# A change to a kernel

A Trainium2 kernel in raw Bass. Each change is traced through the code before it is run; then its result is given, and at the end why.

## The inputs

From the reference program:

~~~python
D_MODEL = 2048
BATCH = 1
SEQ = 256
DEPTH = 2
CHUNK = 64
N_MIXERS = 2
N_ATTN_LAYERS = (DEPTH + 1) // 2
N_SGU_LAYERS = DEPTH // 2
HEAD_DIM = 64
N_HEADS = D_MODEL // HEAD_DIM
N_KV_HEADS = 4
GROUP = N_HEADS // N_KV_HEADS
Q_WIDTH = N_HEADS * HEAD_DIM
KV_WIDTH = N_KV_HEADS * HEAD_DIM
QKV_WIDTH = Q_WIDTH + 2 * KV_WIDTH
WINDOW = 128
WINDOW_CHUNKS = WINDOW // CHUNK
BAND = WINDOW_CHUNKS * CHUNK
ROT_DIM = HEAD_DIM // 4
ROPE_THETA = 500000.0
NEG_INF = -1e30
SGU_BLOCK = 128
SGU_WIDTH = D_MODEL
SGU_GROUPS = 8
SGU_GROUP_DIM = SGU_WIDTH // SGU_GROUPS
D_FF = 4 * D_MODEL
NORM_EPS = 1e-6
POS_OFFSET_MAX = 65536
kernel_name = "hybrid_swa_sink_gmlp_trunk"
_drawn_inputs = setup_inputs
def setup_inputs(seed: int = 0) -> dict:
    key = jax.random.key(seed)
    ks = jax.random.split(key, 16)
    f32 = jnp.float32
    x = jax.random.normal(ks[0], (BATCH, SEQ, D_MODEL), f32)
    offsets = jax.random.randint(ks[1], (BATCH, 1), 0, POS_OFFSET_MAX, dtype=jnp.int32)
    positions = offsets + jnp.arange(SEQ, dtype=jnp.int32)[None, :]
    norm_gains = 1.0 + 0.05 * jax.random.normal(ks[2], (DEPTH, 4, D_MODEL), f32)
    attn_w_qkv = jax.random.normal(ks[3], (N_ATTN_LAYERS, D_MODEL, QKV_WIDTH), f32) * D_MODEL ** -0.5
    attn_w_o = jax.random.normal(ks[4], (N_ATTN_LAYERS, Q_WIDTH, D_MODEL), f32) * Q_WIDTH ** -0.5
    attn_sinks = jax.random.normal(ks[5], (N_ATTN_LAYERS, N_HEADS), f32)
    sgu_w_in = jax.random.normal(ks[6], (N_SGU_LAYERS, D_MODEL, 2 * SGU_WIDTH), f32) * D_MODEL ** -0.5
    sgu_ln_g = 1.0 + 0.05 * jax.random.normal(ks[7], (N_SGU_LAYERS, SGU_WIDTH), f32)
    sgu_ln_b = 0.02 * jax.random.normal(ks[8], (N_SGU_LAYERS, SGU_WIDTH), f32)
    sgu_w_s = jax.random.normal(ks[9], (N_SGU_LAYERS, SGU_GROUPS, SGU_BLOCK, SGU_BLOCK), f32) * SGU_BLOCK ** -0.5
    sgu_b_s = 0.1 * jax.random.normal(ks[10], (N_SGU_LAYERS, SGU_GROUPS, SGU_BLOCK), f32)
    sgu_w_out = jax.random.normal(ks[11], (N_SGU_LAYERS, SGU_WIDTH, D_MODEL), f32) * SGU_WIDTH ** -0.5
    mlp_w_up = jax.random.normal(ks[12], (DEPTH, D_MODEL, D_FF), f32) * D_MODEL ** -0.5
    mlp_w_down = jax.random.normal(ks[13], (DEPTH, D_FF, D_MODEL), f32) * D_FF ** -0.5
    return {"x": x, "positions": positions, "norm_gains": norm_gains,
            "attn_w_qkv": attn_w_qkv, "attn_w_o": attn_w_o, "attn_sinks": attn_sinks,
            "sgu_w_in": sgu_w_in, "sgu_ln_g": sgu_ln_g, "sgu_ln_b": sgu_ln_b,
            "sgu_w_s": sgu_w_s, "sgu_b_s": sgu_b_s, "sgu_w_out": sgu_w_out,
            "mlp_w_up": mlp_w_up, "mlp_w_down": mlp_w_down}
def setup_inputs(seed=0):
    import zlib
    import numpy as np
    out = dict(_drawn_inputs(seed))
    spreads = {}
    factors = {'attn_sinks': 6.809, 'sgu_ln_b': 5.769}
    for name, (base, spread) in spreads.items():
        noise = np.random.default_rng([zlib.crc32(name.encode()), seed]).standard_normal(out[name].shape)
        drawn = base * np.exp(spread * noise) if base else spread * noise
        out[name] = __import__('jax').numpy.asarray(drawn.astype(out[name].dtype))
    for name, factor in factors.items():
        out[name] = (out[name] * factor).astype(out[name].dtype)
    return out
~~~

## The kernel

This version passes the check below. Parts that the changes do not touch are left out, as marked.

~~~python
import math
from contextlib import ExitStack, contextmanager
import numpy as np
import concourse.bass as bass
from concourse import mybir
F32 = mybir.dt.float32
F32R = mybir.dt.float32r
I32 = mybir.dt.int32
ALU = mybir.AluOpType
ACT = mybir.ActivationFunctionType
AX_X = mybir.AxisListType.X
P = 128
SEQ = 256
TOK = SEQ // P
D = 2048
KB = D // P
COL = 512
NB = D // COL
SLAB_KB = 2
SLAB = SLAB_KB * COL
# ... lines 21 to 25 left out
HEADS, HD, KVH = 32, 64, 4
GROUP = HEADS // KVH
PAIRED = GROUP // 2
CHUNK = 64
BANDS = 4
BAND = P // BANDS
ROT = HD // 4
# ... lines 33 to 37 left out
SCALE = 1.0 / math.sqrt(HD)
# ... lines 39 to 43 left out
B_KV, B_Q, B_WO = 0, 1, 5
# ... lines 45 to 59 left out
class Chain:
    def __init__(self, eng, sem):
        self.eng, self.sem, self.n = eng, sem, 0
    def link(self, ins):
        self.n = self.n + 1
        ins.then_inc(self.sem, 1)
        self.eng.wait_ge(self.sem, self.n)
    @contextmanager
    def loop(self, start, end, links):
        before = self.n
        with self.eng.Fori(start, end) as i:
            self.n = (i - start) * links + before
            yield i
        self.n = before + (end - start) * links
def trunk(nc, x, x_first_in, x_cols, pos_cols, gains, w_qkv, w_o, sinks, w_in, ln_g, ln_b, w_s_turned, b_s_cols, w_out,
          w_up, w_down, out):
    ctx = ExitStack()
    with ctx:
        def sb(name, shape, dt=F32):
            return ctx.enter_context(nc.sbuf_tensor(name, shape, dt))
        def bank(name):
            return ctx.enter_context(nc.psum_tensor(name, [P, COL], F32))
        def sem(name):
            return ctx.enter_context(nc.semaphore(name))
        h = sb("h", [P, TOK, D])
        y = sb("y", [P, TOK, D])
        a_hi = sb("a_hi", [P, KB, SEQ], F32R)
        a_lo = sb("a_lo", [P, KB, SEQ], F32R)
        b_hi = sb("b_hi", [P, KB, SEQ], F32R)
        b_lo = sb("b_lo", [P, KB, SEQ], F32R)
# ... lines 90 to 92 left out
        gain = sb("gain", [P, D])
        s = sb("s", [P, TOK, COL])
        work = sb("work", [P, 3072])
        ident = sb("ident", [P, P])
        x_first = sb("x_first", [P, SEQ + 8 * KB])
        warm = sb("warm", [P, 1])
# ... lines 99 to 116 left out
        neg_sink = sb("neg_sink", [P, KVH, 2, 2])
        mx = sb("mx", [P, 2, PAIRED])
        neg_max = sb("neg_max", [P, 2, PAIRED])
        sink_arg = sb("sink_arg", [P, 2, PAIRED])
        sink_exp = sb("sink_exp", [P, 2, PAIRED])
        p_sum = sb("p_sum", [P, 2, PAIRED])
        den = sb("den", [P, 2, PAIRED])
        r_den = sb("r_den", [P, 2, PAIRED])
        stats = sb("stats", [P, TOK, NB, 6])
        moments = sb("moments", [P, TOK, 2])
        yf = y[:, :, :].rearrange("p t n -> p (t n)")
        xT = yf[:, :].rearrange("p (k n) -> p k n", k=KB)
        gain_cols = x_first[:, SEQ:SEQ + 8 * KB]
# ... lines 130 to 144 stand in the diff
        wsT = work[:, D:D + SG * P].rearrange("p (g n) -> p g n", g=SG)
        acc = [bank("acc0"), bank("acc1")]
        tb = [bank("t0"), bank("t1")]
        scores = ctx.enter_context(nc.psum_tensor("scores", [P, 2, COL], F32))
        sc = [scores[:, 0, :], scores[:, 1, :]]
        ob = [bank("o0"), bank("o1")]
        sums_of = [acc, sc]
        junk = a_hi[:, KB - 2:KB, :].rearrange("p k n -> p (k n)")
        last_sum = ob
        x_landed = [sem(f"x_landed{i}") for i in range(len(X_PARTS))]
        h_landed = [sem(f"h_landed{i}") for i in range(len(H_PARTS))]
        part_landed = [sem(f"part_landed{i}") for i in range(HALVED)]
# ... lines 157 to 183 left out
        y_scaled = sem("y_scaled")
        norm_sum = sem("norm_sum")
        norm_mean = sem("norm_mean")
        norm_root = sem("norm_root")
        norm_done = sem("norm_done")
        angles_made = sem("angles_made")
        sincos_made = sem("sincos_made")
        qkv_evac = sem("qkv_evac")
        rotated = sem("rotated")
        kt_filled = sem("kt_filled")
        kt_copied = sem("kt_copied")
        q_turned_made = [sem(f"q_turned_made{t}") for t in range(TOK)]
# ... lines 196 to 203 stand in the diff
        probs_made = sem("probs_made")
        pt_filled = sem("pt_filled")
        pt_copied = sem("pt_copied")
        o_filled = sem("o_filled")
        o_hi = sem("o_hi")
        o_lo = sem("o_lo")
        ws_masked = sem("ws_masked")
        normed = sem("normed")
        gates_made = sem("gates_made")
        gates_ready = sem("gates_ready")
        gated = sem("gated")
        out_ready = sem("out_ready")
        dve_chain = sem("dve_chain")
        block = ctx.enter_context(nc.Block())
        def at_least(eng, sem_, value):
            if not isinstance(value, int) or value > 0:
# ... lines 220 to 231 left out
        def keys(c):
            return (CHUNK, 0) if c == 0 else (2 * CHUNK, (c - 1) * CHUNK)
# ... lines 234 to 237 left out
        def _(sp):
# ... lines 239 to 244 left out
            def load_half(kb):
                i, k = kb // SLAB_KB, kb % SLAB_KB
                sp.dma_start(w_raw[:, i, k * COL:(k + 1) * COL], w_qkv[0][kb * P:(kb + 1) * P, D:D + COL]
# ... lines 248 to 252 left out
            def load_block(blk, w, col, kb0=0, slabs=range(2 * PAIRS)):
                rows = w.rearrange("(k p) n -> p k n", p=P)
                for i in slabs:
                    at_least(sp, lo_made, blk * (2 * PAIRS) + (i + 1 - RAW_SLOTS))
                    src = rows[:, bass.ds(kb0 + i * SLAB_KB, SLAB_KB), bass.ds(col, COL)]
                    sp.dma_start(w_raw[:, i % RAW_SLOTS, :].rearrange("p (k n) -> p k n", k=SLAB_KB), src
                                 ).then_inc(slab_landed[i % RAW_SLOTS], 16)
            def load_mlp(base, layer):
                for q0, q1 in ((0, 1), (1, QUARTERS)):
                    with sp.Fori(q0, q1) as q:
                        with sp.Fori(0, NB) as j:
                            load_block(q * (2 * NB) + j + base, w_up[layer], q * D + j * COL)
                        with sp.Fori(0, NB) as j:
                            load_block(q * (2 * NB) + j + (base + NB), w_down[layer], j * COL, q * KB)
# ... lines 267 to 275 left out
            load_block(B_Q, w_qkv[0], 0, slabs=[0])
            load_h(0)
            load_block(B_Q, w_qkv[0], 0, slabs=[1])
            for n in range(1, len(H_PARTS)):
                load_h(n)
            load_block(B_Q, w_qkv[0], 0, slabs=range(2, 2 * PAIRS))
            def load_slabs(blk, slabs):
                w, col = (w_qkv[0], (blk - B_Q) * COL) if blk < B_WO else (w_o[0], (blk - B_WO) * COL)
                load_block(blk, w, col, slabs=slabs)
            def move_q(g, t):
                sp.wait_ge(q_turned_made[t], g + 1)
                for i in range(BANDS):
                    sp.dma_start(qT[:, t, i, :, :].rearrange("p h n -> p (h n)"),
                                 q_turned[i * BAND:(i + 1) * BAND, t, :].rearrange("p (j n) -> p j n", j=P // BAND)
                                 ).then_inc(q_moved[t], 16)
            def move_p(g, half):
                sp.wait_ge(p_turned_made, g * 2 + (half + 1))
                for i in range(BANDS):
                    sp.dma_start(p_moved[half][:, i, :, :, :].rearrange("p b m n -> p (b m n)"),
# ... lines 295 to 302 stand in the diff
                blk = B_Q + 2 + g
                load_slabs(blk, [2, 3])
# ... lines 305 to 312 stand in the diff
                load_slabs(blk + 1, [1])
            load_slabs(B_WO + 1, range(2, 2 * PAIRS))
            with sp.Fori(2, NB) as j:
                load_block(j + B_WO, w_o[0], j * COL)
            load_mlp(B_MLP0, 0)
            with sp.Fori(0, NB) as j:
                load_block(j + B_V, w_in[0], j * COL + D)
            with sp.Fori(0, NB) as j:
                load_block(j + B_U, w_in[0], j * COL)
            with sp.Fori(0, NB) as j:
                load_block(j + B_OUT, w_out[0], j * COL)
            load_mlp(B_MLP1, 1)
            for n in range(UNITS):
                t, c = n // NB, n % NB
                f = slice(c * COL, (c + 1) * COL)
                sp.wait_ge(out_ready, n + 1)
                sp.dma_start(out[0, t * P:(t + 1) * P, f], h[:, t, f]).then_inc(out_stored, 16)
            sp.wait_ge(out_stored, 16 * UNITS)
        @block.gpsimd
        def _(pool):
            nc.gpsimd.memset(ident[:, :], 0.0).then_inc(consts_made, 1)
            pool.wait_ge(consts_made, 1)
            nc.gpsimd.affine_select(out=ident[:, :], in_=ident[:, :], compare_op=ALU.not_equal, fill=1.0,
                                    base=0, pattern=[[-1, P]], channel_multiplier=1).then_inc(consts_made, 1)
            for i in range(HALF):
                f = float(np.float32(THETA) ** np.float32(-2.0 * i / ROT))
                nc.gpsimd.memset(freq[:, i:i + 1], f).then_inc(consts_made, 1)
            nc.gpsimd.memset(work[:, 0:COL].rearrange("p (m n) -> p m n", m=PAIRED)[:, :, CHUNK:P], 0.0
                             ).then_inc(consts_made, 1)
            def load_row(n, dst, row):
                pool.dma_start(dst, row.partition_broadcast(P)).then_inc(row_landed[n], 16)
            pool.wait_ge(pt_filled, 2)
            load_row(0, gain[:, :], gains[0, 1])
            pool.dma_start(bs_cols[:, :], b_s_cols).then_inc(bs_landed, 16)
            pool.wait_ge(y_scaled, 2 * NB)
            load_row(1, gain[:, :], gains[0, 3])
            nc.gpsimd.memset(wsT[CHUNK:P, :, 0:CHUNK], 0.0).then_inc(ws_masked, 1)
            pool.dma_start(wsT[0:CHUNK, :, :], w_s_turned[0:CHUNK]).then_inc(ws_landed, 16)
            pool.dma_start(wsT[CHUNK:P, :, CHUNK:P], w_s_turned[CHUNK:P, :, CHUNK:P]).then_inc(ws_landed, 16)
            pool.wait_ge(b_ready, up_index(0, QUARTERS, 0))
            load_row(3, lnb, ln_b[0])
            pool.wait_ge(y_scaled, 4 * NB)
            pool.wait_ge(h_ready, 2 * UNITS)
            pool.wait_ge(half_done, B_V + 1)
            load_row(2, gain[:, :], ln_g[0])
            pool.wait_ge(normed, 2 * NB)
            load_row(4, gain[:, :], gains[1, 1])
            pool.wait_ge(y_scaled, 6 * NB)
            load_row(5, gain[:, :], gains[1, 3])
        @block.tensor
        def _(pe):
            def multiply_slab(blk, act_hi, act_lo, i, t, bank=acc, back=2, parts=range(SLAB_KB), more=False, held=False):
                if i == 0 and not (isinstance(blk, int) and blk <= B_Q):
# ... lines 366 to 368 left out
                for k in parts:
                    kb = i * SLAB_KB + k
                    tok = slice(t * P, (t + 1) * P)
                    col = slice(k * COL, (k + 1) * COL)
# ... lines 373 to 387 left out
            def transpose_unit(n, use0):
# ... lines 389 to 391 left out
                for k in range(4):
                    f = (4 * pair + k) * P
                    last = nc.tensor.transpose(tb[n % 2][:, k * P:(k + 1) * P], h[:, t, f:f + P], ident[:, :])
# ... lines 395 to 410 left out
            def kv_block():
                tok = [slice(t * P, (t + 1) * P) for t in range(TOK)]
                for kb in range(KB - SLAB_KB):
                    i, k = kb // SLAB_KB, kb % SLAB_KB
                    halved = i < HALVED and k == 0
                    w1, w2 = (w[:, i, k * COL:(k + 1) * COL] for w in (w_hi, w_lo))
# ... lines 417 to 440 left out
            h_base = [0]
            def plain_block(blk, x_hi, x_lo, hooks=None, between=None, j=0, back=2, bank=None, more=False, held=False):
                for pair in range(PAIRS):
                    for half in range(TOK):
                        multiply(blk, x_hi, x_lo, pair, half, (between or {}).get((pair, half)), j, back, bank, more, held)
                        for step in (hooks or {}).get((pair, half), ()):
                            step()
            def first_down(blk, index):
                for pair in range(PAIRS):
                    pe.wait_ge(b_ready, index(pair + 1))
                    for half in range(TOK):
# ... lines 452 to 460 stand in the diff
                    for a in range(2):
                        for e in range(2):
                            row = slice(e * HD, (e + 1) * HD)
# ... lines 464 to 470 stand in the diff
                for i in (1, 0):
                    nk, _ = keys(2 * half + i)
                    for m in range(PAIRED):
# ... lines 474 to 480 stand in the diff
                    for e in range(2):
                        if moved:
                            p = p_moved[half][0:nk, :, i, 2 * e:2 * e + 2, :].rearrange("p h a n -> p h (a n)")
                        else:
# ... lines 485 to 515 stand in the diff
                    if isinstance(q, int):
                        if first:
                            first_block(blk, use0)
                        else:
                            plain_block(blk, a_hi, a_lo)
                        for j in range(1, NB):
                            plain_block(blk + j, a_hi, a_lo, j=j)
                    else:
                        with pe.Fori(0, NB // 2) as j:
                            for odd in range(2):
                                plain_block(j * 2 + (blk + odd), a_hi, a_lo, j=odd)
                    first_down(blk + NB, lambda j: b_index(layer, q, j))
# ... lines 528 to 534 left out
                with pe.Fori(1, QUARTERS - 1) as q:
                    quarter(q, q * (2 * NB) + base, False)
                quarter(QUARTERS - 1, base + (QUARTERS - 1) * 2 * NB, False, then, True)
            pe.wait_ge(zeros_made, 1)
            idle_products(8)
            kv_block()
            def transpose_k(t):
                pe.wait_ge(consts_made, 2)
                pe.wait_ge(rotated, 1)
                for g in range(KVH):
                    last = nc.tensor.transpose(tb[t][:, g * P:(g + 1) * P], k_sb[:, t, g * P:(g + 1) * P],
                                               ident[:, :])
# ... lines 547 to 553 stand in the diff
            for j in range(1, NB - 1):
                plain_block(j + B_WO, b_hi, b_lo, j=j)
            last_block(B_WO + NB - 1, 0)
            mlp(B_MLP0, 0, 0, T_V)
            first_block(B_V, T_V)
            for j in range(1, NB):
                plain_block(j + B_V, a_hi, a_lo, j=j)
            def gate(c):
                for t in range(TOK):
                    pe.wait_ge(normed, 2 * c + t + 1)
                    at_least(pe, gates_ready, 2 * (c - 1) + t + 1)
                    for i in range(2):
# ... lines 566 to 584 left out
        def _(act):
# ... lines 586 to 593 left out
            def split_next(blk, *slabs):
                for i in slabs:
                    if not (isinstance(blk, int) and blk == BLOCKS - 1 and i + 2 * LEAD >= 2 * PAIRS):
                        split_slab(*slab_ahead(blk, i))
# ... lines 598 to 607 left out
            def turned_to_b(n, j):
                act.wait_ge(s_turned, n + 1)
                nc.scalar.activation(b_hi[:, bass.ds(j * 4, 4), :], sT, ACT.Copy).then_inc(b_hi_made, 1)
# ... lines 611 to 625 left out
            def kv_block(evac):
                def raw_x(kb):
                    return x_first[:, 0:SEQ] if kb == 0 else xT[:, kb, :]
# ... lines 629 to 631 left out
                def split_half(kb):
                    i, k = kb // SLAB_KB, kb % SLAB_KB
                    col = slice(k * COL, (k + 1) * COL)
# ... lines 635 to 658 left out
                evac(0)
                evac(1)
                split_next(B_KV, 5, 6)
            def first_block(blk, use0, norm, evac):
# ... lines 663 to 684 left out
                evac(0)
                split_ahead(blk, 2)
                evac(1)
# ... lines 688 to 698 left out
            def square_y(blk, j, t, n):
                act.wait_ge(acc_free, blk * 2 + (t + 1))
                at_least(act, y_squared, j * TOK + (n + t))
                nc.scalar.activation(junk, y[:, t, bass.ds(j * COL, COL)], ACT.Square,
                                     accum_out=ssq[:, t, bass.ds(j, 1)]).then_inc(y_squared, 1)
# ... lines 704 to 719 left out
            def mlp(base, layer, use0, n, then):
# ... lines 721 to 729 left out
                def quarter(q, blk, first, last):
# ... lines 731 to 755 left out
                    if last:
                        with act.Fori(1, NB - 1) as j:
                            product_to_y(blk + NB, j, n)
                        last_block(blk + 2 * NB - 1, n, then)
                    else:
                        with act.Fori(1, NB) as j:
                            product_to_y(blk + NB, j)
                quarter(0, base, True, False)
                with act.Fori(1, QUARTERS - 1) as q:
                    quarter(q, q * (2 * NB) + base, False, False)
                quarter(QUARTERS - 1, base + (QUARTERS - 1) * 2 * NB, False, True)
            for k in range(SLAB_KB):
                act.dma_start(w_raw[:, 0, k * COL:(k + 1) * COL], w_qkv[0][k * P:(k + 1) * P, D:D + COL]
                              ).then_inc(slab_landed[0] if k else part_landed[0], 16)
            act.wait_ge(consts_made, 2)
            nc.scalar.activation(warm[:, :], ident[:, 0:1], ACT.Sqrt)
            def kv_evac(t):
                product_done(act, B_KV, t)
                once = sc[t][:, 0:256].rearrange("p (g d) -> p g d", g=KVH)
                nc.scalar.activation(k_sb[:, t, :].rearrange("p (g e d) -> p g e d", g=KVH, e=2),
                                     once.unsqueeze(2).to_broadcast([P, KVH, 2, HD]), ACT.Copy,
                                     scale=r_in[:, t:t + 1]).then_inc(qkv_evac, 1)
                nc.scalar.activation(v_band[:, 2 * t, :], sc[t][:, 256:512], ACT.Copy, scale=r_in[:, t:t + 1]
# ... lines 779 to 785 left out
            split_ahead(B_Q, 0)
            split_ahead(B_Q, 1)
            for t in range(TOK):
                act.wait_ge(kt_filled, t + 1)
                nc.scalar.activation(kT[:, :, t * P:(t + 1) * P],
                                     tb[t][:, :].rearrange("p (g n) -> p g n", g=KVH), ACT.Copy
                                     ).then_inc(kt_copied, 1)
                split_next(B_Q, 4 + t)
            split_next(B_Q, 6)
            q_evac(B_Q, 0)
            q_evac(B_Q, 1)
            split_next(B_Q, 7)
            def exponentials(g, half):
                act.wait_ge(max_made, g * 2 + (half + 1))
                for i in range(2):
# ... lines 801 to 808 stand in the diff
            def copy_pT(g, half):
                act.wait_ge(pt_filled, half + 1)
                for i in range(2):
                    nk, _ = keys(2 * half + i)
                    last = nc.scalar.activation(pT[half][0:nk, i, :], tb[i][0:nk, :], ACT.Copy)
                last.then_inc(pt_copied, 1)
            def split_o(g, half):
                act.wait_ge(o_filled, g * 2 + (half + 1))
                for i in range(2):
                    c = 2 * half + i
                    last = nc.scalar.activation(b_hi[:, bass.ds(g * PAIRED, PAIRED), c * CHUNK:(c + 1) * CHUNK],
                                                ob[half][:, i * 256:i * 256 + 256].rearrange(
# ... lines 821 to 846 stand in the diff
                square_y(B_WO, 0, t, 0)
            nc.scalar.activation(warm[:, :], ident[:, 0:1], ACT.Sqrt)
            with act.Fori(1, NB - 1) as j:
                product_to_y(B_WO, j, 0)
            last_block(B_WO + NB - 1, 0, (0, 2))
            mlp(B_MLP0, 0, 0, 2 * NB, (T_V, 4))
            def v_tile(j, t):
                read_out(j + B_V, t, y[:, t, j * COL:(j + 1) * COL], ACT.Gelu_apprx_tanh, j).then_inc(acc_free, 1)
            def v_evac(j):
                for t in range(TOK):
                    v_tile(j, t)
# ... lines 858 to 884 left out
            nc.scalar.activation(warm[:, :], ident[:, 0:1], ACT.Sqrt)
            with act.Fori(1, NB - 1) as j:
# ... lines 887 to 890 left out
        def _(dve):
            chain = Chain(dve, dve_chain)
            link = chain.link
# ... lines 894 to 901 left out
            def split_next(blk, *slabs):
                for i in slabs:
                    if not (isinstance(blk, int) and blk == BLOCKS - 1 and i + 2 * LEAD >= 2 * PAIRS):
                        split_slab(*slab_ahead(blk, i))
# ... lines 906 to 931 left out
            def low_of_b(n, j):
                dve.wait_ge(b_hi_made, n + 1)
                at = (slice(None), bass.ds(j * 4, 4))
# ... lines 935 to 938 left out
            def update_h(n, done=h_ready):
                pair, t = UNIT[n]
                f = slice(pair * COL, (pair + 1) * COL)
# ... lines 942 to 952 left out
            def kv_block():
                def low_of_x(kb):
                    dve.wait_ge(x_hi, kb + 1)
                    nc.vector.scalar_tensor_tensor(
                        out=a_lo[:, kb, :], in0=x_first[:, 0:SEQ] if kb == 0 else xT[:, kb, :],
                        scalar=gain_cols[:, kb:kb + 1],
                        in1=a_hi[:, kb, :].bitcast(F32), op0=ALU.mult, op1=ALU.subtract).then_inc(x_lo, 1)
                def split_half(kb):
                    i, k = kb // SLAB_KB, kb % SLAB_KB
                    col = slice(k * COL, (k + 1) * COL)
# ... lines 963 to 976 left out
                link(nc.vector.tensor_tensor(sum_sq[:, :], pre_ssq[:, 0, :], pre_ssq[:, 1, :], ALU.add))
# ... lines 978 to 980 left out
            def first_block(blk, use0, norm):
# ... lines 982 to 997 left out
                link(nc.vector.tensor_tensor(sum_sq[:, :], pre_ssq[:, 0, :], pre_ssq[:, 1, :], ALU.add))
# ... lines 999 to 1003 left out
            def tile_to_y(blk, j, add, t):
                dst = y[:, t, bass.ds(j * COL, COL)]
# ... lines 1006 to 1018 left out
            def scale_y(j, t, n):
                dst = y[:, t, bass.ds(j * COL, COL)]
                dve.wait_ge(y_squared, j * TOK + (n + t + 1))
                nc.vector.tensor_tensor(dst, dst, gain[:, bass.ds(j * COL, COL)], ALU.mult).then_inc(y_scaled, 1)
            def scale_to_s(t, n):
                dve.wait_ge(y_squared, n + 2 * (NB - 1) + t + 1)
                nc.vector.tensor_tensor(s[:, t, :], last_sum[t][:, :], gain[:, D - COL:D], ALU.mult
# ... lines 1026 to 1033 left out
            def finish_y(blk0, add, n, then=None):
# ... lines 1035 to 1040 left out
                link(nc.vector.tensor_reduce(sum_sq[:, :], ssq[:, :, 0:NB - 1], AX_X, ALU.add))
# ... lines 1042 to 1058 left out
            def mlp(base, layer, use0, n, then):
# ... lines 1060 to 1062 left out
                def quarter(q, blk, first, last):
# ... lines 1064 to 1074 left out
                    with dve.Fori(2 if first else 1, NB) as j:
# ... lines 1076 to 1094 left out
                with dve.Fori(1, QUARTERS - 1) as q:
# ... lines 1096 to 1098 left out
            def rotary_angles():
                dve.wait_ge(pos_landed, 16)
                link(nc.vector.tensor_copy(pos_f[:, :], pos_i[:, :]))
# ... lines 1102 to 1104 left out
                link(last)
                for i in range(2):
                    last = nc.vector.tensor_scalar(turns[:, i], ang[:, :, :], 1.0 / TWO_PI, 0.25 * i, ALU.mult, ALU.add)
                link(last)
                link(nc.vector.tensor_scalar(turns[:, :, :, :], turns[:, :, :, :], ROUNDER, None, ALU.add))
                link(nc.vector.tensor_scalar(turns[:, :, :, :], turns[:, :, :, :], ROUNDER, None, ALU.subtract))
                for n, part in enumerate((PI_1, PI_2, PI_3)):
# ... lines 1112 to 1115 left out
                    link(last)
                link(nc.vector.tensor_scalar(red[:, 1], red[:, 1], math.pi / 2, None, ALU.add))
# ... lines 1118 to 1121 left out
            def rotate(x, tiles, heads):
                t1, t2 = x[:, :, :, 0:HALF], x[:, :, :, HALF:ROT]
                n = tiles.stop - tiles.start
                sin, cos = (sincos[:, i, tiles].unsqueeze(2).to_broadcast([P, n, heads, HALF]) for i in range(2))
                part = [rot[:, i, tiles, 0:heads, :] for i in range(4)]
                nc.vector.tensor_tensor(part[0], t1, cos, ALU.mult)
                nc.vector.tensor_tensor(part[1], t2, sin, ALU.mult)
                nc.vector.tensor_tensor(part[2], t2, cos, ALU.mult)
                link(nc.vector.tensor_tensor(part[3], t1, sin, ALU.mult))
                nc.vector.tensor_tensor(t1, part[0], part[1], ALU.subtract)
                nc.vector.tensor_tensor(t2, part[2], part[3], ALU.add).then_inc(rotated, 1)
            dve.wait_ge(sincos_made, 1)
            dve.wait_ge(qkv_evac, 2)
            rotate(k_sb.rearrange("p t (h d) -> p t h d", h=GROUP), slice(0, TOK), GROUP)
            split_next(B_KV, 7)
# ... lines 1137 to 1146 stand in the diff
            def turn_q(t, before):
                dve.wait_ge(rotated, before + (t + 1))
                nc.vector.transpose(q_turned[:, t, :].rearrange("p (j h n) -> p j h n", j=P // BAND, h=PAIRED),
                                    s[:, t, :].rearrange("p (h r j) -> p j h r", h=PAIRED, r=BAND)
                                    ).then_inc(q_turned_made[t], 1)
# ... lines 1152 to 1158 stand in the diff
                sink = sink_rows[rows, :].rearrange("p (g h e) -> p h g e", g=KVH, h=PAIRED)[:, hp]
# ... lines 1160 to 1176 stand in the diff
                    rows = scores[:, :, 2 * i * P:(2 * i + 2) * P].rearrange("p e (a n) -> p e a n", a=2)[:, :, :, 0:nk]
                    last = nc.vector.tensor_reduce(mx[:, i, :].rearrange("p (e a) -> p e a", e=2), rows, AX_X, ALU.max)
                link(last)
                link(nc.vector.scalar_tensor_tensor(out=neg_max[:, :, :], in0=mx[:, :, :], scalar=-SCALE,
                                                    in1=sink, op0=ALU.mult, op1=ALU.min))
                nc.vector.tensor_tensor(sink_arg[:, :, :], neg_max[:, :, :], sink, ALU.subtract
                                        ).then_inc(max_made, 1)
            def normalise(g, half):
                dve.wait_ge(exp_made, g * 2 + (half + 1))
                link(nc.vector.tensor_tensor(den[:, :, :], p_sum[:, :, :], sink_exp[:, :, :], ALU.add))
# ... lines 1187 to 1202 stand in the diff
                for i in range(2):
                    c = 2 * half + i
                    at = (slice(None), bass.ds(g * PAIRED, PAIRED), slice(c * CHUNK, (c + 1) * CHUNK))
# ... lines 1206 to 1236 stand in the diff
                    split_next(blk, 4)
                    split_o(g, 0)
# ... lines 1239 to 1247 stand in the diff
            dve.wait_ge(row_landed[0], 16)
            for t in range(TOK):
                scale_y(0, t, 0)
            finish_y(B_WO, False, 0, (0, 2))
            mlp(B_MLP0, 0, 0, 2 * NB, (T_V, 4))
            first_block(B_V, T_V, 4)
            def v_stats(j):
                for t in range(TOK):
                    dve.wait_ge(acc_free, j * 2 + (2 * B_V + t + 1))
                    nc.vector.bn_stats(stats[:, t, bass.ds(j, 1), :].rearrange("p a n -> p (a n)"),
                                       y[:, t, bass.ds(j * COL, COL)]).then_inc(dve_chain, 1)
                    chain.n = chain.n + 1
            v_stats(0)
            with chain.loop(1, NB - 1, TOK) as j:
# ... lines 1262 to 1267 left out
            dve.wait_ge(dve_chain, chain.n)
            for t in range(TOK):
                last = nc.vector.bn_aggr(moments[:, t, :], stats[:, t].rearrange("p j n -> p (j n)"))
            link(last)
# ... lines 1272 to 1279 left out
            def layer_norm(c):
                f = slice(c * COL, (c + 1) * COL)
                for t in range(TOK):
                    last = nc.vector.scalar_tensor_tensor(out=y[:, t, f], in0=y[:, t, f], scalar=moments[:, t, 0:1],
                                                          in1=gain[:, f], op0=ALU.subtract, op1=ALU.mult)
                link(last)
# ... lines 1286 to 1296 left out
            def apply_gates(j):
                for t in range(TOK):
                    dve.wait_ge(acc_free, j * 2 + (2 * B_U + t + 1))
                    nc.vector.tensor_tensor(s[:, t, :], s[:, t, :], y[:, t, bass.ds(j * COL, COL)], ALU.mult
# ... lines 1301 to 1309 left out
            with dve.Fori(1, NB) as j:
# ... lines 1311 to 1325 left out
def kernel(**inputs):
# ... lines 1327 to 1329 left out
    sent = {
        "x": x,
        "x_first": np.concatenate([x[0].T[0:P], gains.reshape(8 * KB, P).T], axis=1),
        "x_cols": x[0].T.reshape(KB, P, SEQ).transpose(1, 0, 2),
# ... lines 1334 to 1357 left out
~~~

## The check

Each version is built for the chip and then run in the instruction-level simulator with its race detector on. The run must end, and the outputs must be finite and agree with the reference within bounds. A version can fail by a data race, a semaphore race, a deadlock, NaN or inf, wrong values, a read of memory that it has not written, or a refusal by the build. The simulator fills memory that was never written with NaN and refuses most reads of bytes that still belong to an earlier tile. The race detector takes semaphore waits and drains, with what follows from them, as order. Queue order serves between TensorE's matmuls and transposes, except in the row-tile case below; on another engine it does not order a compute instruction's write after an earlier compute instruction's read, whatever the distance. It also counts as data races, when nothing orders them, two engines on one PSUM bank and 32-partition quadrant, reads included; two matmuls from different row tiles of one tiling mode into one bank and quadrant; and two Pool instructions in which different Q7 cores both read or both write the same 16 partitions, the cores being counted from each operand's start partition. A wait on an engine's compute instruction covers its earlier compute instructions. Most reads of SBUF or PSUM bytes last written under another tensor's name are refused, padding included.

## Change 1, to the kernel above

~~~diff
--- before.py
+++ after.py
@@ -130,15 +130,13 @@
         k_sb = yf[:, 0:1024].rearrange("p (t n) -> p t n", t=TOK)
         kT = yf[:, 1024:2048].rearrange("p (g n) -> p g n", g=KVH)
         qT = yf[:, 2048:3072].rearrange("p (t i h n) -> p t i h n", t=TOK, i=BANDS, h=PAIRED)
-        k_cur = yf[:, 3072:3072 + SEQ]
         probs = [buf[:, 0:1024].rearrange("p (b n) -> p b n", b=2) for buf in (work, gain)]
         pT = [buf.rearrange("p (b n) -> p b n", b=2) for buf in (yf[:, 0:1024], work[:, 1024:2048])]
         p_moved = [buf.rearrange("p (i b m n) -> p i b m n", i=BANDS, b=2, m=PAIRED)
                    for buf in (yf[:, 0:1024], work[:, 1024:2048])]
         p_turned = gain[:, 1024:2048]
-        q_turned = gain[:, 1024:2048].rearrange("p (t n) -> p t n", t=TOK)
+        q_turned = yf[:, 3072:4096].rearrange("p (t n) -> p t n", t=TOK)
         v_band = work[:, 2048:2816].rearrange("p (v n) -> p v n", v=3)
-        v_cur = work[:, 2816:3008].rearrange("p (v n) -> p v n", v=3)
         s_first = y[:, :, 0:COL]
         sT = work[:, 0:4 * SEQ].rearrange("p (k n) -> p k n", k=4)
         lnb = work[:, 0:D]
@@ -196,8 +194,7 @@
         q_moved = [sem(f"q_moved{t}") for t in range(TOK)]
         p_turned_made = sem("p_turned_made")
         p_landed = [sem(f"p_landed{half}") for half in range(2)]
-        k_copied = sem("k_copied")
-        v_copied = sem("v_copied")
+        v_ready = sem("v_ready")
         scores_made = sem("scores_made")
         max_made = sem("max_made")
         exp_made = sem("exp_made")
@@ -295,8 +292,8 @@
                                  p_turned[i * BAND:(i + 1) * BAND, :].rearrange("p (j n) -> p j n", j=P // BAND)
                                  ).then_inc(p_landed[half], 16)
             load_slabs(B_Q + 1, range(2 * PAIRS))
+            move_q(0, 0)
             load_slabs(B_Q + 2, [0])
-            move_q(0, 0)
             move_q(0, 1)
             load_slabs(B_Q + 2, [1])
             for g in range(KVH - 1):
@@ -305,8 +302,12 @@
                 move_p(g, 0)
                 load_slabs(blk, [4, 5])
                 move_p(g, 1)
-                load_slabs(blk, [6])
-                move_q(g + 1, 0)
+                if g < KVH - 2:
+                    load_slabs(blk, [6])
+                    move_q(g + 1, 0)
+                else:
+                    move_q(g + 1, 0)
+                    load_slabs(blk, [6])
                 load_slabs(blk, [7])
                 load_slabs(blk + 1, [0])
                 move_q(g + 1, 1)
@@ -452,9 +453,7 @@
                         multiply(blk, b_hi, b_lo, pair, half)
             def score(g, half):
                 pe.wait_ge(q_moved[half], (g + 1) * (16 * BANDS))
-                if half == 0:
-                    pe.wait_ge(k_copied, g + 1)
-                else:
+                if half == 1:
                     pe.wait_ge(exp_made, g * 2 + 1)
                 for i in range(2):
                     nk, k0 = keys(2 * half + i)
@@ -464,7 +463,7 @@
                             queries = qT[row, half, 2 * i + a, :, :]
                             last = nc.tensor.matmul(scores[:, e, (2 * i + a) * P:(2 * i + a) * P + nk],
                                                     lhsT=queries.rearrange("p h n -> p (h n)"),
-                                                    rhs=k_cur[row, k0:k0 + nk], start=True, stop=True)
+                                                    rhs=kT[row, g, k0:k0 + nk], start=True, stop=True)
                 last.then_inc(scores_made, 1)
             def transpose_p(g, half):
                 pe.wait_ge(probs_made, g * 2 + (half + 1))
@@ -474,7 +473,7 @@
                         last = nc.tensor.transpose(tb[i][0:nk, m * P:(m + 1) * P],
                                                    probs[half][:, i, m * P:m * P + nk], ident[:, :])
                 last.then_inc(pt_filled, 1)
-            def weigh_half(half, moved):
+            def weigh_half(g, half, moved):
                 for i in (1, 0):
                     c = 2 * half + i
                     nk, _ = keys(c)
@@ -485,31 +484,34 @@
                             p = pT[half][0:nk, i, e * 256:(e + 1) * 256].rearrange("p (a h n) -> p h a n",
                                                                                    a=2, h=PAIRED)
                         last = nc.tensor.matmul(ob[half][e * HD:(e + 1) * HD, i * 256:i * 256 + 256],
-                                                lhsT=v_cur[0:nk, (0, 0, 1, 2)[c], :], rhs=p, start=True, stop=True)
+                                                lhsT=v_band[0:nk, (0, 0, 1, 2)[c], g * HD:(g + 1) * HD], rhs=p, start=True, stop=True)
                 last.then_inc(o_filled, 1)
             def weigh_v(g, half):
                 pe.wait_ge(pt_copied, half + 1)
-                pe.wait_ge(v_copied, g + 1)
                 at_least(pe, o_lo, g * 2 + half)
-                weigh_half(half, False)
+                weigh_half(g, half, False)
             def weigh_both(g):
                 for half in range(2):
                     pe.wait_ge(p_landed[half], (g + 1) * (16 * BANDS))
-                pe.wait_ge(v_copied, g + 1)
+                pe.wait_ge(v_ready, 1)
                 at_least(pe, o_lo, g * 2)
-                weigh_half(0, True)
-                weigh_half(1, True)
+                weigh_half(g, 0, True)
+                weigh_half(g, 1, True)
             def attend(blk, g, x_hi, x_lo, in_o=False):
-                steps = {(0, 0): [lambda: score(g, 0)], (1, 0): [lambda: score(g, 1)]}
                 between = {}
                 if in_o:
-                    steps[1, 1] = [lambda: transpose_p(g, 0), lambda: pe.wait_ge(o_lo, 2 * (KVH - 1))]
-                    steps[2, 0] = [lambda: weigh_v(g, 0)]
-                    steps[2, 1] = [lambda: transpose_p(g, 1), lambda: pe.wait_ge(o_lo, 2 * KVH - 1)]
+                    steps = {
+                        (0, 0): [lambda: weigh_both(g - 1), lambda: score(g, 0)],
+                        (1, 0): [lambda: score(g, 1)],
+                        (1, 1): [lambda: transpose_p(g, 0), lambda: pe.wait_ge(o_lo, 2 * g)],
+                        (2, 0): [lambda: weigh_v(g, 0)],
+                        (2, 1): [lambda: transpose_p(g, 1), lambda: pe.wait_ge(o_lo, 2 * g + 1)],
+                        (3, 0): [lambda: pe.wait_ge(o_lo, 2 * g + 2)],
+                    }
                     between = {(3, 0): lambda: weigh_v(g, 1)}
-                    steps[3, 0] = [lambda: pe.wait_ge(o_lo, 2 * KVH)]
                 else:
-                    steps[3, 1] = [lambda: weigh_both(g)]
+                    steps = {(0, 1): [lambda: weigh_both(g - 1)] * (g > 0) + [lambda: score(g, 0)],
+                             (1, 1): [lambda: score(g, 1)]}
                 plain_block(blk, x_hi, x_lo, steps, between, back=1)
             def mlp(base, layer, use0, then):
                 def quarter(q, blk, first, then=None, last=False):
@@ -547,7 +549,7 @@
                 last.then_inc(kt_filled, 1)
             plain_block(B_Q, a_hi, a_lo, {(1, 1): [lambda: transpose_k(0)], (2, 0): [lambda: transpose_k(1)]})
             pe.wait_ge(kt_copied, 2)
-            with pe.Fori(0, KVH - 1) as g:
+            for g in range(KVH - 1):
                 attend(g + (B_Q + 1), g, a_hi, a_lo)
             pe.wait_ge(o_lo, 2 * (KVH - 2))
             attend(B_WO, KVH - 1, b_hi, b_lo, in_o=True)
@@ -801,8 +803,14 @@
                     nk, _ = keys(2 * half + i)
                     for m in range(PAIRED):
                         e, a = m // 2, m % 2
-                        nc.scalar.activation(probs[half][:, i, m * P:m * P + nk],
-                                             scores[:, e, (2 * i + a) * P:(2 * i + a) * P + nk], ACT.Exp,
+                        p = probs[half][:, i, m * P:(m + 1) * P]
+                        row = scores[:, e, (2 * i + a) * P:(2 * i + a) * P + nk]
+                        if g < KVH - 1:
+                            p = p.rearrange("p (j r) -> p r j", r=BAND)[:, 0:nk * BAND // P, :]
+                            row = row.rearrange("p (r j) -> p r j", j=P // BAND)
+                        else:
+                            p = p[:, 0:nk]
+                        nc.scalar.activation(p, row, ACT.Exp,
                                              bias=neg_max[:, i, m:m + 1], scale=SCALE,
                                              accum_out=p_sum[:, i, m:m + 1])
                 nc.scalar.activation(sink_exp[:, :, :], sink_arg[:, :, :], ACT.Exp).then_inc(exp_made, 1)
@@ -821,26 +829,31 @@
                                                     "p (h n) -> p h n", h=PAIRED), ACT.Copy)
                 last.then_inc(o_hi, 1)
             def attend(blk, g, evac):
-                split_next(blk, 0, 1)
+                if evac:
+                    split_next(blk, 0, 1)
+                if g > 0:
+                    split_o(g - 1, 0)
+                    split_o(g - 1, 1)
                 exponentials(g, 0)
-                split_next(blk, 2, 3)
-                exponentials(g, 1)
                 if evac:
+                    split_next(blk, 2, 3)
+                    exponentials(g, 1)
                     split_next(blk, 4, 5)
                     q_evac(blk, 0)
                     split_next(blk, 6)
                     q_evac(blk, 1)
-                    split_o(g, 0)
-                    split_o(g, 1)
                     split_next(blk, 7)
                 else:
+                    split_next(blk, 0, 1, 2, 3)
+                    exponentials(g, 1)
                     copy_pT(g, 0)
                     split_next(blk, 4)
                     split_o(g, 0)
                     split_next(blk, 5, 6, 7)
                     copy_pT(g, 1)
                     split_o(g, 1)
-            with act.Fori(0, KVH - 1) as g:
+            nc.scalar.activation(warm[:, :], ident[:, 0:1], ACT.Exp)
+            for g in range(KVH - 1):
                 attend(g + (B_Q + 1), g, True)
             attend(B_WO, KVH - 1, False)
             for t in range(TOK):
@@ -1137,10 +1150,9 @@
             split_ahead(B_Q, 0)
             dve.wait_ge(acc_free, 2 * B_KV + 2)
             nc.vector.tensor_copy(v_band[0:CHUNK, 1, :], v_band[CHUNK:P, 0, :])
-            link(nc.vector.tensor_copy(v_band[CHUNK:P, 1, :], v_band[0:CHUNK, 2, :]))
+            nc.vector.tensor_copy(v_band[CHUNK:P, 1, :], v_band[0:CHUNK, 2, :]).then_inc(v_ready, 1)
             split_ahead(B_Q, 1)
             split_ahead(B_Q, 2)
-            split_next(B_Q, 6)
             def rotate_q(blk, t):
                 dve.wait_ge(acc_free, blk * 2 + (t + 1))
                 rotate(s[:, t:t + 1, :].rearrange("p t (h d) -> p t h d", h=GROUP), slice(t, t + 1), GROUP)
@@ -1152,7 +1164,7 @@
             for t in range(TOK):
                 rotate_q(B_Q, t)
                 turn_q(t, 1)
-            split_next(B_Q, 7)
+                split_next(B_Q, 6 + t)
             dve.wait_ge(sinks_landed, 16)
             for hp in range(PAIRED):
                 rows = slice(hp * BAND, (hp + 1) * BAND)
@@ -1160,17 +1172,8 @@
                 last = nc.vector.tensor_scalar(neg_sink[rows, :, :, :],
                                                sink.unsqueeze(3).to_broadcast([BAND, KVH, 2, 2]), -1.0, None, ALU.mult)
             link(last)
-            def copy_k(g):
-                if isinstance(g, int):
-                    k_now = kT[:, g, :]
-                else:
-                    k_now = kT[:, bass.ds(g, 1), :].rearrange("p g n -> p (g n)")
-                nc.vector.tensor_copy(k_cur, k_now).then_inc(k_copied, 1)
-            def copy_v(g):
-                v_now = v_band[:, :, g * HD:(g + 1) * HD] if isinstance(g, int) else v_band[:, :, bass.ds(g * HD, HD)]
-                nc.vector.tensor_copy(v_cur, v_now).then_inc(v_copied, 1)
             def row_max(g, half):
-                sink = neg_sink[:, bass.ds(g, 1), :, :].rearrange("p g e a -> p g (e a)").to_broadcast([P, 2, PAIRED])
+                sink = neg_sink[:, g:g + 1, :, :].rearrange("p g e a -> p g (e a)").to_broadcast([P, 2, PAIRED])
                 dve.wait_ge(scores_made, g * 2 + (half + 1))
                 for i in range(2):
                     nk, _ = keys(2 * half + i)
@@ -1187,16 +1190,18 @@
                 link(nc.vector.reciprocal(r_den[:, :, :], den[:, :, :]))
                 for i in range(2):
                     nk, _ = keys(2 * half + i)
+                    nk = P if g < KVH - 1 else nk
                     p = probs[half][:, i, :].rearrange("p (m n) -> p m n", m=PAIRED)[:, :, 0:nk]
                     last = nc.vector.tensor_tensor(p, p, r_den[:, i, :].unsqueeze(2).to_broadcast([P, PAIRED, nk]),
                                                    ALU.mult)
                 last.then_inc(probs_made, 1)
             def turn_p(g, half):
                 dve.wait_ge(probs_made, g * 2 + (half + 1))
-                dve.wait_ge(q_moved[1] if half == 0 else p_landed[0], (g + 1) * (16 * BANDS))
+                if half == 1:
+                    dve.wait_ge(p_landed[0], (g + 1) * (16 * BANDS))
                 nc.vector.transpose(p_turned.rearrange("p (j m n) -> p j m n", j=P // BAND, m=2 * PAIRED),
                                     probs[half].rearrange("p b n -> p (b n)").rearrange(
-                                        "p (m r j) -> p j m r", m=2 * PAIRED, r=BAND)
+                                        "p (m j r) -> p j m r", m=2 * PAIRED, r=BAND)
                                     ).then_inc(p_turned_made, 1)
             def split_o(g, half):
                 dve.wait_ge(o_hi, g * 2 + (half + 1))
@@ -1206,31 +1211,34 @@
                     o = ob[half][:, i * 256:i * 256 + 256].rearrange("p (h n) -> p h n", h=PAIRED)
                     last = nc.vector.tensor_tensor(b_lo[at], o, b_hi[at].bitcast(F32), ALU.subtract)
                 last.then_inc(o_lo, 1)
-            LINKS = 2 * 4 + TOK
             def attend(blk, g, evac):
+                if evac:
+                    split_next(blk, 0)
                 row_max(g, 0)
-                split_next(blk, 0, 1)
-                normalise(g, 0)
+                if g > 0:
+                    split_o(g - 1, 0)
+                    split_o(g - 1, 1)
                 if evac:
+                    split_next(blk, 1)
+                    normalise(g, 0)
+                    row_max(g, 1)
                     turn_p(g, 0)
-                    row_max(g, 1)
                     split_next(blk, 2, 3)
                     normalise(g, 1)
                     turn_p(g, 1)
-                    split_next(blk, 4)
-                    copy_k(g + 1)
-                    split_next(blk, 5)
+                    if g < KVH - 2:
+                        split_next(blk, 4)
                     rotate_q(blk, 0)
-                    dve.wait_ge(p_landed[1], (g + 1) * (16 * BANDS))
                     turn_q(0, g * TOK + 3)
-                    split_next(blk, 6)
+                    if g == KVH - 2:
+                        split_next(blk, 4)
+                    split_next(blk, 5, 6)
                     rotate_q(blk, 1)
                     turn_q(1, g * TOK + 3)
-                    split_o(g, 0)
-                    split_o(g, 1)
-                    copy_v(g + 1)
                     split_next(blk, 7)
                 else:
+                    split_next(blk, 0, 1)
+                    normalise(g, 0)
                     row_max(g, 1)
                     split_next(blk, 2, 3)
                     normalise(g, 1)
@@ -1239,9 +1247,7 @@
                     split_next(blk, 5, 6, 7)
                     split_o(g, 1)
             dve.wait_ge(kt_copied, 2)
-            copy_k(0)
-            copy_v(0)
-            with chain.loop(0, KVH - 1, LINKS) as g:
+            for g in range(KVH - 1):
                 attend(g + (B_Q + 1), g, True)
             attend(B_WO, KVH - 1, False)
             to_y(B_WO, 0, False)
~~~

### Trace

1. The hunks in order:
- Views: `k_cur` and `v_cur` go. `q_turned` moves from `gain[:, 1024:2048]` to `yf[:, 3072:4096]`.
- Semaphores: `k_copied` and `v_copied` go, `v_ready` comes.
- SP: `move_q(0, 0)` is issued before one slab load, and the order differs for g = 2.
- PE: `score` drops its half-0 wait and reads `kT[row, g, ...]`. `weigh_half` reads `v_band`. `weigh_both(g - 1)` moves into the next block. The loops become Python loops.
- ACT: `exponentials` stores probabilities permuted for g < 3. `split_o` moves one block later. A warm-up Exp is added.
- DVE: `v_ready` is incremented. `normalise` covers 128 columns for g < 3. `turn_p` reads `(m j r)` and loses one wait. `attend` is reordered, and the chain loop goes.

2. Does `q_turned` collide in `yf`? `k_sb` is 0:1024, `kT` 1024:2048, `qT` 2048:3072 and `q_turned` 3072:4096, so they are disjoint. The older user is `xT`. The first `turn_q` follows `rotate_q`'s `dve.wait_ge(acc_free, blk * 2 + (t + 1))`, which ACT signals after its kv block, and PE had consumed both parts of x by then. For a later overwrite, `row_max(g, 0)` waits `scores_made`, and `score` waited `q_moved[half]`, so the DMA that reads `q_turned` is over. That holds for t = 1 through `row_max(g, 1)`.

3. Is `qT` overwritten too early? `move_q(g + 1, 0)` waits `q_turned_made[0] >= g + 2`. That increment comes after `row_max(g, 1)`, hence after both score groups of g. It is ordered.

4. What replaces `k_copied` for the `scores` bank? At g = 0 the earlier reader is `kv_evac`; `q_moved` descends from `acc_free` of B_Q, later on ACT. At g = 1, `weigh_both(0)` comes first in the same hook and waits `p_landed[1] >= 64`, which descends from `probs_made` 2 and `exp_made` 2. The same applies at g = 3 in hook (0, 0). Half 1 keeps `exp_made, g * 2 + 1`. No race is found.

5. `turn_p(g, 0)` no longer waits on anything for `p_turned`. At g = 1, DVE first runs `split_o(0, 0)` and `split_o(0, 1)`, waiting `o_hi` 1 and 2. These follow `o_filled`, and `weigh_both(0)` had waited both `p_landed`. So the old DMA reads of `p_turned` and PE's reads of `p_moved` are finished. At g = 0 there is no earlier `turn_p`, and `q_turned` no longer shares the bytes.

6. Values of V: the second copy carries `v_ready`, and DVE's wait on `acc_free` precedes it. `weigh_both(0)` waits 1 before the first read. Later reads, `weigh_v(3, ...)` included, follow on PE. The slices `g * HD:(g + 1) * HD` reach 256 at g = 3, which fits `[3, 256]`.

7. Deadlock around the shifted work: for g = 1, PE runs `weigh_both(0)` then `score(1, 0)`. It needs `o_lo >= 0`. ACT does `split_o(0, *)` then `exponentials(1, 0)`; DVE does `row_max(1, 0)` then `split_o(0, *)`. `row_max` needs only PE's score, so there is no cycle here. For g = 2, `weigh_both(1)` needs `o_lo` 2, given in DVE's block 1. Before B_WO, `o_lo >= 4` comes from `split_o(1, *)` in block 2. In B_WO, `o_lo` 6, 7 and 8 are awaited after their sources are issued. `RAW_SLOTS` and `slab_ahead` are left out, so the slab pacing cannot be closed.

8. The permutation. BAND = 32 and P // BAND = 4. Key n = 4r + j is stored at column 32j + r. With nk = 128 all of r = 0..31 is written. `turn_p` reads `(m j r)` in 32 by 32 blocks, leaving r on the partition, and the move places partition r, part j at 4r + j. The key mapping is right.

9. What about nk = 64? `keys(0)` gives `(64, 0)`, used for half 0, i = 0. Then `p[:, 0:nk * BAND // P, :]` keeps r = 0..15. Each m writes columns 0..15, 32..47, 64..79 and 96..111. The rest are 16..31, 48..63, 80..95 and 112..127.

Who writes those? The Pool instruction is `nc.gpsimd.memset(work[:, 0:COL]...[:, :, CHUNK:P], 0.0)`, unchanged by the diff. It covers 64..127 of each m. Columns 80..95 and 112..127 are therefore zero, but 16..31 and 48..63 are not covered. The old layout had its padding exactly at 64..127; the new one does not.

10. Who reads them? At g = 0, `nk = P if g < KVH - 1 else nk` gives 128, and `tensor_tensor(p, p, r_den...)` reads `probs[0][:, 0, ...]` over all 128 columns of every m. For m = 0 that includes `work[:, 16:32]` and `work[:, 48:64]`. Afterwards `turn_p(0, 0)` reads the whole 1024 columns too.

Could an earlier write have filled them? The printed users of `work` are `pT[1]`/`p_moved[1]` at 1024:2048, `v_band` at 2048:2816, `sT` and `lnb` in later layers, and `wsT`. None writes 0:512 before g = 0. Left-out lines might, but none is printed, and the startup memset exists precisely because this padding has no other writer.

11. Would the values reach an output? r = 16..31 lands at partitions 64..127 of `p_moved[0]`, and `weigh_half` takes `[0:nk]` with nk = 64. At g = 3 the natural layout writes columns 0..63 and `transpose_p` reads only those. So the final values would avoid the bad bytes. The read itself, of NaN-filled never-written bytes, still happens in `normalise`, and the check refuses that.

12. The Exp at g = 0 now also overwrites 64..79 and 96..111, which the Pool memset wrote. ACT's printed wait is `consts_made, 2`, short of the memset's increment. `max_made` from DVE would carry the order if DVE waited for all constants in lines left out. That is undecided, and no finding rests on it.

13. The last gain reload: `load_row(0, ...)` waits `pt_filled` 2. PE ran `weigh_both(2)` before that, so `p_turned` is free, and `transpose_p(3, 1)` had finished with `probs[1]`. It is ordered.

14. Weighing: ordering around the moved buffers and dropped copies appears to hold. The permuted store leaves half of the 64-key padding outside the memset, and the first `normalise(0, 0)` reads it on every schedule. The forecast is a read of memory never written, with NaN on the way as the alternative name for the same fault.

Verdict before the run: it reads memory that it has not written, or goes out of bounds (chance of passing: 10 in 100).

### Result

The version read memory that it had not written, or went out of bounds.

~~~text
RuntimeError: Attempt to read data for sbuf tensor work (id: 17) accessed memory that's partially uninitialized
~~~

## Trying a fix

Steps 9 and 10 found this fault: the message's `work` is `probs[0]`, and its partially uninitialized bytes are columns 16..31 and 48..63 of each `m`, first read by `normalise(0, 0)`. The startup memset must zero the upper half of every 32-column part.

~~~diff
--- before.py
+++ after.py
@@ -339,5 +339,5 @@
                 f = float(np.float32(THETA) ** np.float32(-2.0 * i / ROT))
                 nc.gpsimd.memset(freq[:, i:i + 1], f).then_inc(consts_made, 1)
-            nc.gpsimd.memset(work[:, 0:COL].rearrange("p (m n) -> p m n", m=PAIRED)[:, :, CHUNK:P], 0.0
+            nc.gpsimd.memset(work[:, 0:COL].rearrange("p (j r) -> p j r", r=BAND)[:, :, CHUNK * BAND // P:BAND], 0.0
                              ).then_inc(consts_made, 1)
             def load_row(n, dst, row):
~~~

The memset now covers 16..31 of all sixteen 32-column parts, exactly what the 64-key Exp leaves out, and no longer overlaps the Exp writes at g < 3. The `consts_made` count is unchanged, and the order that served `turn_p` likely reaches `normalise` too. At g = 3 the natural layout rewrites 0..63 before they are read. The remaining risk is a hidden fault, mainly slab pacing in left-out lines. Chance of passing: 84 in 100.

The patched version passed the check.

The pass confirms that columns 16..31 and 48..63 of each `m` were the missing writes (the old memset already zeroed 80..95 and 112..127), in the simulator only, since the patched version was not run on a chip. It cures the fault: every column that `normalise(0, 0)` and `turn_p(0, 0)` read now has a writer. No wait is added and no overlap or part of the change is given up. The forecast's "likely reaches `normalise`" guessed at left-out lines; the run reported no race there.

## Why change 1 failed

The rule comes from the message: a VectorE read such as `normalise`'s that covers bytes never written is refused, whether or not their values reach an output. Before the change, the 64-key store filled columns 0..63 of each `m` and the memset 64..127, which together covered every column that `turn_p` read. Only the checker objects, by the code: `weigh_half` takes `[0:nk]` with nk = 64, and `accum_out` sums only written columns. By the same reading the patch changes no output value; it gives the bytes that are read a defined value.

The trace in hindsight. Steps 9 and 10 decided it, and they hold. A label in step 13 is wrong: `load_row(0, ...)` is the first printed reload of `gain`, not the last, since rows 1, 2, 4 and 5 follow. Step 10 left open whether a left-out line writes `work[:, 0:512]` first; the message settles that at least part of those columns had no writer. Step 12's overlap of Exp and memset, at 64..79 and 96..111, rested on left-out waits. The patched version does not have it at g = 0, because its memset touches only columns that the Exp skips for g < 3. Step 7 left slab pacing open on `RAW_SLOTS` and `slab_ahead`; the passing run shows no deadlock there.

To carry over. When a store changes to a permuted layout, or a reader widens, recompute which of the columns read the store leaves unwritten, and check that a memset or another write ordered before the first read covers at least those, for the shortest row (here nk = 64). Here `turn_p` read the full row before the change too, so the new layout alone would have exposed the gap.
